# A change to a kernel

A Trainium2 kernel in raw Bass. Each change is traced through the code before it is run; then its result is given, and at the end why.

## The inputs

From the reference program:

~~~python
D_MODEL = 2048
BATCH = 1
SEQ = 256
DEPTH = 2
N_MIXERS = 4
HEAD_DIM = 128
N_HEADS = D_MODEL // HEAD_DIM
N_KV_HEADS = 4
GROUP = N_HEADS // N_KV_HEADS
INNER = N_HEADS * HEAD_DIM
KV_WIDTH = N_KV_HEADS * HEAD_DIM
IDX_HEADS = 16
IDX_DIM = 64
DSA_TOPK = 256
MOBA_BLOCK = 256
MOBA_TOPK = 3
RET_HEADS = 8
RET_QK_DIM = D_MODEL // RET_HEADS
RET_V_DIM = 2 * RET_QK_DIM
RET_INNER = RET_HEADS * RET_V_DIM
RET_CHUNK = 128
Q_BLOCK = 128
ROPE_THETA = 10000.0
EPS = 1e-6
NEG = -1e30
A_WIDTHS = (INNER, KV_WIDTH, KV_WIDTH, INNER, IDX_HEADS * IDX_DIM, IDX_DIM, IDX_HEADS)
B_WIDTHS = (INNER, KV_WIDTH, KV_WIDTH, INNER)
C_WIDTHS = (RET_HEADS * RET_QK_DIM, RET_HEADS * RET_QK_DIM, RET_INNER, RET_INNER)
D_WIDTHS = (INNER, INNER, INNER, INNER, N_HEADS)
DEPTH_2 = 1
NSA_HEADS = 8
NSA_KV_HEADS = 2
NSA_GROUP = NSA_HEADS // NSA_KV_HEADS
NSA_DIM = NSA_HEADS * HEAD_DIM
NSA_KV_DIM = NSA_KV_HEADS * HEAD_DIM
CMP_BLOCK = 32
CMP_STRIDE = 16
SEL_BLOCK = 64
SEL_TOPK = 16
def setup_inputs(seed=0):
    out = dict(first_inputs(seed))
    for name, value in second_inputs(seed + 1).items():
        if name != "x":
            out[name + "_2"] = value
    return out
def setup_inputs(seed=0):
    import zlib
    import numpy as np
    out = dict(_drawn_inputs(seed))
    spreads = {}
    factors = {'a_norm': 2.769,
     'a_q_norm': 8.0,
     'a_k_norm': 8.0,
     'b_norm': 8.0,
     'b_q_norm': 8.0,
     'b_k_norm': 8.0,
     'norm1_w_2': 17.15,
     'dn_norm_w_2': 60.224,
     'cmp_pe_k_2': 200.0,
     'cmp_pe_v_2': 200.0,
     'norm2_w_2': 31.648,
     'norm_f_w_2': 21.952,
     'cmp_w1_k_2': 14.158,
     'cmp_w2_k_2': 14.779,
     'cmp_w1_v_2': 4.279,
     'cmp_w2_v_2': 3.425}
    for name, (base, spread) in spreads.items():
        noise = np.random.default_rng([zlib.crc32(name.encode()), seed]).standard_normal(out[name].shape)
        drawn = base * np.exp(spread * noise) if base else spread * noise
        out[name] = __import__('jax').numpy.asarray(drawn.astype(out[name].dtype))
    for name, factor in factors.items():
        out[name] = (out[name] * factor).astype(out[name].dtype)
    return out
~~~

## The kernel

This version passes the check below. Parts that the changes do not touch are left out, as marked.

~~~python
from collections import namedtuple
from contextlib import ExitStack
import itertools
import numpy as np
import concourse.bass as bass
from concourse import mybir
F32 = mybir.dt.float32
F32R = mybir.dt.float32r
U16 = mybir.dt.uint16
ALU = mybir.AluOpType
ACT = mybir.ActivationFunctionType
AX = mybir.AxisListType
P = 128
T = 256
TB = T // P
D = 2048
CH = 512
QK = 4
HK = 2
NC_D = D // CH
NH, NKV, HD = 16, 4, 128
GRP = NH // NKV
# ... lines 23 to 26 left out
REMOVED = -3e38
N2 = 8
NC2 = (T - 32) // 16 + 1
DH = 8
PH = 2
# ... lines 32 to 39 stand in the diff
RAW_BY_DMA = ((0, 0), (0, 1), (0, 2), (1, 0), (1, 1))
HQ = 4
LEVELS = 7
BK, BLOCK_LEVELS = 32, 5
PADC = 32
# ... lines 45 to 56 left out
def shape_constants():
    out = {"identity": np.eye(P)}
    q, s = np.arange(P)[:, None], np.arange(T)[None, :]
    out["causal"] = np.concatenate([np.where(s[:, :P] <= q, 0, NEG), np.where(s <= q + P, 0, NEG)], 1)
    for name, w in (("", HD), ("_index", ID)):
        inv = np.float32(10000.0) ** (-np.arange(0, w, 2, dtype=np.float32) / np.float32(w))
        ang = np.arange(T, dtype=np.float32)[:, None] * inv[None, :]
        blocks = lambda a: a.reshape(TB, P, w).transpose(1, 0, 2).reshape(P, TB * w)
        out["cos" + name] = blocks(np.concatenate([np.cos(ang), np.cos(ang)], 1))
        out["sin" + name] = blocks(np.concatenate([-np.sin(ang), np.sin(ang)], 1))
# ... lines 67 to 81 left out
ON_ONE = {
# ... lines 83 to 90 left out
    "dve_pair_out": "gate_taken up_taken pair_joined join_step",
# ... lines 92 to 99 left out
class Signals:
# ... lines 101 to 115 left out
    def at(self, name, *key):
        sem = self.sem(name)
        if self.told is None:
            return sem, 1
# ... lines 120 to 133 stand in the diff
            tokens, source, room = f"gate and up {part}", "x.d", "d"
        elif ch.xs == "H":
            tokens, source, room = f"down {part}", f"h{part}.d", "d"
        else:
            tokens, source, room = ch.name[0], {"a": "go.a", "b": "go.b", "c": "mx.c"}[ch.name[0]], ch.name[0]
        place = place_of(ch)
        blocks.append(Block(ch.first + 2 * place, ch, tokens, source, order_of(ch)[place], room))
    return blocks
def weight_plan():
    chunks, at = [], 0
    def add(name, parts, taker, quads=4, row0=0, k0=0, xs="X", fresh=None, tiles=QK):
        nonlocal at
        chunks.append(Chunk(name, at, quads, parts, sum(p[2] for p in parts), row0, k0, xs, fresh, taker, tiles))
        at += quads
    one = lambda w, col, width=CH: [(w, col, width)]
    for l in "ab":
        w, o, x = l + "_w_in", l + "_w_out", "x." + l
        if l == "a":
            add("a.i0", one(w, INDEX_COL), "act", fresh=x)
            add("a.i1", one(w, INDEX_COL + CH), "act")
            add("a.kw", one(w, INDEX_COL + IH * ID, ID + IH), "act", quads=1, tiles=D // P)
        add(l + ".k", one(w, 2048), "act", fresh=x if l == "b" else None)
        add(l + ".v", one(w, 2560), "act")
        for g in range(NKV):
# ... lines 158 to 166 stand in the diff
            add(f"c.{n}{i}", one(w, DN_COL + c * DH * HD + i * CH), "act", fresh="x.c" if n + str(i) == "q0" else None)
            if n + str(i) == "q0":
                add("c.nar", [(w, GATE_COL, 3 * N2), (w, AB_COL, 2 * DH)], "act", quads=1, tiles=D // P)
    for i in range(2):
        add(f"c.z{i}", one(w, Z_COL + i * CH), "act")
    for i in range(3):
        add(f"c.kv{i}", one(w, KV_COL + i * CH), "act")
    for i in range(2):
        add(f"c.nq{i}", one(w, Q_COL + i * CH), "act")
    for i in range(8):
        add(f"c.mg{i}", one(w, MERGE_COL + i * CH), "act")
    for c in range(NC_D):
# ... lines 179 to 186 stand in the diff
            add(f"d.gu{j}", one("w_ffn_gate_2", j * CH), "pair", quads=8, fresh="x.d" if j == 0 else None)
        add(f"d.p{p}c01", one("w_ffn_down_2", 0), "both", quads=2 * n, row0=done * CH, xs="H", fresh=f"h{p}.d")
        if p < len(FF_PARTS) - 1:
            add(f"d.p{p}c23", one("w_ffn_down_2", 2 * CH), "both", quads=2 * n, row0=done * CH, xs="H")
        else:
            for c in (2, 3):
                add(f"d.p{p}c{c}", one("w_ffn_down_2", c * CH), "dve", quads=n, row0=done * CH, xs="H")
        done += n
    return chunks
def side_plan(chunks):
    by = {c.name: c for c in chunks}
    starts = {}
    def begin(visit, *task):
        starts.setdefault(visit, []).append(task)
    first = lambda n: 4 * by[n].first
    after = lambda n: 4 * (by[n].first + by[n].quads)
    begin(0, "second_turn")
    for c in range(2, NC_D):
        begin(4 * c - 6, "turn", "x.a", c)
    for c in range(NC_D):
        begin(8 + c, "squares", "a", c)
    begin(11, "roots", "a")
# ... lines 209 to 213 left out
    for l in "ab":
        begin(after(l + ".k"), "keys", l)
        for g in range(NKV):
            begin(after(f"{l}.q{g}"), "queries", l, g)
            begin(after(l + ".q0") + 6 + 24 * g + (g >= 2), "attend", l, g)
            begin(after(f"{l}.g{g}"), "gate", l, g)
        for c in range(3):
            begin(after(f"{l}.g{c}") + 2, "halves", "go." + l, c)
            begin(first(l + ".g3") + 4 * (c + 1), "joined", "go." + l, c)
        begin(after(l + ".g3") + 1, "halves", "go." + l, 3)
        begin(after(l + ".g3") + 8, "joined", "go." + l, 3)
# ... lines 225 to 234 stand in the diff
        begin(after(before + ".o3") + 7, "joined", "x." + l, 3)
    begin(after("c.nar") + 1, "narrow", "c.nar")
    begin(after("c.nar") + 4, "dn_gates")
    for c, n in enumerate("qkv"):
# ... lines 239 to 259 left out
    for c in range(2):
        begin(first("c.mg7") + 4 * (c + 1), "turn", "on.c", c)
        begin(first("c.mg7") + 4 * (c + 3), "turn", "od.c", c)
    begin(after("c.mg7"), "merge_gates")
    for c in range(NC_D):
# ... lines 265 to 296 left out
def memory(nc, ctx):
    M = Names()
    sb = lambda name, shape, dt=F32: ctx.enter_context(nc.sbuf_tensor(name, shape, dt))[tuple(slice(0, n) for n in shape)]
    M.X = sb("X", [P, TB, D])
    XH, XL = sb("XH", [P, D // P, T], F32R), sb("XL", [P, D // P, T], F32R)
    M.W = [sb(f"W{i}", [P, QK, CH]) for i in range(3)]
    M.WH = [sb(f"WH{i}", [P, QK, CH], F32R) for i in range(3)]
    M.WL = [sb(f"WL{i}", [P, QK, CH], F32R) for i in range(2)]
    bank = lambda name: ctx.enter_context(nc.psum_tensor(name, [P, CH], F32))
    M.ACC = [bank(f"ACC{t}") for t in range(TB)]
    M.TP = [bank(f"TP{i}") for i in range(2)]
    M.banks = ctx.enter_context(nc.psum_tensor("SCPV", [P, 4, CH], F32))[:, :, :]
    M.SC, M.PV = [M.banks[:, i, :] for i in range(2)], [M.banks[:, 2 + i, :] for i in range(2)]
    M.consts = sb("consts", [P, CONST_COLS])
    c = lambda n: M.consts[:, CONST_AT[n][0]:CONST_AT[n][1]]
    by_block = lambda n: c(n).rearrange("p (t w) -> p t w", t=TB)
    M.ident, M.causal = c("identity"), c("causal")
    M.cos, M.sin, M.cos_i, M.sin_i = by_block("cos"), by_block("sin"), by_block("cos_index"), by_block("sin_index")
    M.gains = sb("gains", [P, 4, D // P])
    M.ss, M.rs = sb("sums_of_squares", [P, 5, NC_D, TB]), sb("reciprocal_roots", [P, 5, TB])
    M.sq8, M.NM, M.SUM = sb("head_squares", [P, 16]), sb("maxima", [P, GRP, TB]), sb("denominators", [P, GRP, TB])
    M.rq = [sb(f"query_roots{g}", [P, TB, GRP]) for g in range(2)]
    M.small = sb("small_tables", [P, 8, TB * DH])
    M.NAR = sb("narrow", [P, TB, NAR])
    M.dn_norms, roots = sb("delta_norms", [P, 2, 8]), sb("root_steps", [P, 116])
    M.root_of, M.root_room, n = {}, {}, 0
    for name, size in dict(norm=TB, keys=8, queries=8, dn0=8, dn1=8, dn_out=16).items():
        M.root_of[name], M.root_room[name], n = roots[:, n:n + size], roots[:, n + size:n + 2 * size], n + 2 * size
    early = ExitStack()
    A = early.enter_context(nc.sbuf_tensor("arena", [P, 22720], F32))
    def cut(at, *shape):
        n = 1
        for d in shape:
            n *= d
        assert at + n <= 22720
        flat = A[:, at:at + n]
        names = "abcd"[:len(shape)]
        return flat if len(shape) == 1 else flat.rearrange(f"p ({' '.join(names)}) -> p {' '.join(names)}", **dict(zip(names, shape)))
    M.G = [cut(1024 * i, TB, CH) for i in range(2)]
    M.QI, M.QIT = cut(0, TB, IH * ID), cut(2048, IH // 2, T)
    M.K, M.KT, M.V, M.Q = cut(4096, TB, CH), cut(5120, NKV, T), cut(6144, TB, CH), cut(7168, TB, D)
    M.TM, M.SQ = cut(11264, 2 * CH), cut(12288, 2 * CH)
    own_att = lambda at: (cut(at, GRP, T), [cut(at + 1024 + 384 * i, 3 * P) for i in range(2)], [cut(at + 1792 + 384 * i, 3 * P) for i in range(2)],
                          [cut(at + 2560 + 384 * i, 3 * P) for i in range(2)])
    M.att = own_att(13312)
    M.REL, M.SCORE, M.MASK = [cut(16640 + 384 * i, 3 * P) for i in range(4)], cut(18176, 3 * P), cut(18560, 3 * P)
    M.NT = {"a.kw": cut(6144, T), "c.nar": cut(12288, T)}
    M.KW, M.KI, M.WI, M.KIT, M.TOP = cut(18944, TB, ID + IH), cut(21200, TB, 2, 2 * ID), cut(19360, TB, IH), cut(21712, 2, T), cut(19648, TB, 8)
    M.tables = cut(19664, 4, TB, HD)
    M.QKG = cut(20688, 2, 2, HD)
    M.YT = [cut(1024 * c, HQ, T) for c in range(3)]
    M.m4 = []
    for spare in (12288, 9216):
        room = [3072 + 512 * n for n in range(12)] + [spare + 512 * n for n in range(5)]
# ... lines 351 to 355 left out
        for n, at in dict(TB=room[11], PB=room[11] + 256, LB=room[16], MB=room[16] + 256, SB=room[10]).items():
            m[n] = cut(at, TB, HQ, BK)
        M.m4.append(m)
    M.dn_squares = cut(9216, TB, DH * HD)
    M.RAW = [cut(9216 + 1024 * c, TB, CH) for c in range(3)]
    M.RAW_TURNED = [cut(9216 + 1024 * c, QK, T) for c in range(3)]
    M.RAW_HALVES = cut(17408, 1024).bitcast(U16).rearrange("p (u t w) -> p u t w", u=2, t=TB)
    M.RAW_CROSSED = cut(18432, 1024).bitcast(U16).rearrange("p (n q) -> p n q", q=P)
    M.KV = cut(12288, TB, 6 * 2 * HD)
    M.OD, M.ZG = cut(15360, TB, DH * HD), cut(17408, TB, DH * HD)
    dn = {}
    at = 19456
    for n, size in dict(ones=P, tri=P, lower=P, levels=2 * P, blocks=P, small=6 * BK, conv=24 * 4, dt=DH, alog=DH).items():
        dn[n], at = cut(at, size), at + size
    M.dn, M.dn_consts = dn, cut(19456, 6 * P + 6 * BK)
    M.TM3 = cut(20848, 1024)
    M.MG0, M.MG1 = cut(0, TB, D), cut(9216, TB, D)
    M.HT, M.quarters = [cut(i * HD, HD) for i in range(2)], cut(2 * HD, 2 * NC2)
    M.W1, M.BL = cut(4096, 32, HD), cut(8192, 32, PADC)
    M.att3 = own_att(4096)
    M.BD, M.CP, M.CPT = cut(7424, 2, HQ, HD), cut(8448, TB, P), cut(8704, TB, P)
    M.Q2, M.KC = cut(9216, TB, N2 * HD), cut(11264, 4, T)
    M.ON = cut(17408, TB, N2 * HD)
    M.KS, M.KCT, M.GV4 = cut(19456, 4, T), cut(20480, 2 * PADC), cut(20544, 2 * P)
    M.CW, M.MC, M.NG = cut(21872, 2, HD + 32), cut(22192, TB * HQ * PADC + HQ + TB), cut(22454, HD)
    M.H1, M.GB = [cut(22582 + 30 * j, 2 * NC2) for j in range(2)], cut(22642, 3, TB, N2)
    M.GBS, M.CS = cut(22690, TB, HQ), cut(22698, TB * HQ)
    M.PROBS, M.PROBS_TURNED = cut(13312 + 1792, 6 * P), cut(13312 + 2560, 6 * P)
    M.PROB_HALVES = cut(16640, 6 * P).bitcast(U16).rearrange("p (u w) -> p u w", u=2)
    M.PROBS_CROSSED = cut(16640 + 6 * P, 6 * P).bitcast(U16).rearrange("p (n q) -> p n q", q=P)
    pair = lambda at: (cut(at, 1024), cut(at + 1024, 1024))
    rooms = {l: pair(2048) for l in "ab"} | {"c": pair(7168)}
    early.close()
# ... lines 389 to 395 stand in the diff
    SG, H = [sb(f"SG{i}", [P, TB, CH]) for i in range(2)], [sb(f"H{i}", [P, TB, CH]) for i in range(2)]
    M.SG, M.H = SG, H
    HH, HL = sb("HH", [P, D // P, T], F32R), sb("HL", [P, D // P, T], F32R)
    M.NF = sb("final_gain", [P, D])
    M.WL.append(sb("WL2", [P, QK, CH], F32R))
    late = [sb(f"turning{i}", [P, 1024]) for i in range(3)]
    rooms["d"] = (late[0], late[1])
    form_hi, form_lo = sb("form_hi", [P, 4, HK, P], F32R), sb("form_lo", [P, 4, HK, P], F32R)
    third = sb("third_combination", [P, HK, CH])
    two = M.NF.rearrange("p (n k w) -> p n k w", n=2, k=HK)
# ... lines 406 to 417 stand in the diff
                "mx": [cut(at, QK, T) for at in (4096, 5120, 6144, 4096)], "x.d": [cut(at, QK, T) for at in (5120, 6144, 4096, 5120)],
                "h": [late[2].rearrange("p (k q) -> p k q", k=QK)] * 4}
    M.hi, M.lo = {"X": XH, "H": HH}, {"X": XL, "H": HL}
    return M
def sp_program(K):
    nc, M, a, at, did = K.nc, K.M, K.a, K.at, K.did
    sp = nc.sync
    def cross(key, c):
        own, crossed = M.HALVES[K.room(key)], M.CROSSED[K.room(key)]
        sp.wait_ge(*at("low_halves", key, c))
        sp.wait_ge(*at("high_halves", key, c))
# ... lines 429 to 439 left out
    for visit in sorted(K.starts):
        for name, *args in K.starts[visit]:
            if name == "halves":
                crossings.setdefault((visit + 1) // 4 + 4, []).append((visit, cross, args))
            if name == "dn_raw":
                crossings.setdefault((visit + 1) // 4 + 4, []).append((visit, cross_raw, args))
            if name == "attend":
                for p in range(GRP // 2):
                    at_visit = visit + PROBS_SPLIT + 6 * p
                    crossings.setdefault((at_visit + 1) // 4 + 4, []).append((at_visit, cross_probs, args + [p]))
    for ch in K.chunks:
        for q in range(ch.quads):
# ... lines 452 to 457 left out
            if n - 3 in K.block_at:
                sp.wait_ge(*at("combined", K.block_at[n - 3], 4))
# ... lines 460 to 462 left out
            place = 0
            second = {"pair": [("w_ffn_up_2", *ch.parts[0][1:])], "both": [(ch.parts[0][0], ch.parts[0][1] + CH, CH)]}
            for w, col, width in second[ch.taker] if ch.taker in second and q % 2 else ch.parts:
                src = a[w][0][row:row + ch.tiles * P, col:col + width].rearrange("(k p) n -> p k n", p=P)
                if ch.tiles != QK:
                    for half in range(2):
                        ks = slice(half * ch.tiles // 2, (half + 1) * ch.tiles // 2)
                        sp.dma_start(tiles_of(M.W[n % 3], ch, half)[:, :, place:place + width], src[:, ks, :]).then_inc(*did(f"weights_landed{n % 3}", n, place, half, by=16))
# ... lines 471 to 477 left out
                sp.dma_start(M.W[n % 3][:, :, place:place + width], src).then_inc(*did(f"weights_landed{n % 3}", n, place, by=16))
# ... lines 479 to 485 left out
def pe_program(K):
    nc, M, at, did = K.nc, K.M, K.at, K.did
# ... lines 488 to 528 left out
    def heads_attended(l, g, QT, PT, kt, vt):
        for i in range(GRP + 2):
# ... lines 531 to 545 left out
            if i >= 2:
# ... lines 547 to 552 left out
                MM(PV[b][:, HD:2 * HD], PT[b][:, 2 * P:3 * P], vt(1), start=False, stop=True).then_inc(*did("outputs_multiplied", l, g, h))
# ... lines 554 to 558 left out
        return (M.att if l in "ab" else M.att3)[2]
    def attend(l, g):
# ... lines 561 to 567 left out
        for offset in range(3, PROBS_READ + 8):
# ... lines 569 to 576 left out
            if 0 <= p < GRP // 2 and rest < 2:
# ... lines 578 to 582 left out
                MM(PV[b][:, HD:2 * HD], PT[b][:, 2 * P:3 * P], v(1), start=False, stop=True).then_inc(*did("outputs_multiplied", l, g, h))
# ... lines 584 to 654 left out
    def dn(i):
        m, banks, y = M.m4[i], M.banks, M.YT
        block = lambda c, h, t: y[c][:, h, t * P:(t + 1) * P]
# ... lines 658 to 897 left out
    def two_chunks(ch, visit, taken):
        hi, lo, order, place = M.hi[ch.xs], M.lo[ch.xs], order_of(ch), place_of(ch)
        for i, x in enumerate(order):
            if i == place:
                visit = seven_products(ch, x, visit, ends=i == len(order) - 1)
                continue
            for c in range(2):
                n = ch.first + 2 * i + c
                WH, WL = M.WH[n % 3], M.WL[K.pair(n)]
                for half in range(QK // HK):
                    pe.wait_ge(*at("weights_rest", n, half))
                    if ch.fresh and c == 0:
                        pe.wait_ge(*at("turned", ch.fresh, 2 * x + half))
                    for t in range(TB):
                        if i == 0 and half == 0:
                            if c == 0:
                                pe.wait_ge(*at(*taken[t], t))
                            else:
                                wait_empty(f"SC{t}")
# ... lines 917 to 923 stand in the diff
                        ins.then_inc(*did("multiplied", n, half, t))
                        sides_of(tasks, K.starts, visit, live)
                        visit += 1
        for t in range(TB):
            emptied[f"SC{t}"] = ("up_taken", int(ch.name[4:]), t) if ch.taker == "pair" else ("acc_taken_dve", ch.name[:-2] + ch.name[-1], t)
        return visit
    def seven_products(ch, x, visit, ends):
        b, hi, lo = K.block_at[ch.first + 2 * place_of(ch)], M.hi[ch.xs], M.lo[ch.xs]
        block = K.blocks[b]
        g, u = block.quad, block.quad + 1
        tokens = lambda a, t, k: a[:, QK * x + k:QK * x + k + HK, t * P:(t + 1) * P]
        A11, A12, A22 = [(tokens(hi, t, k), tokens(lo, t, k)) for t, k in ((0, 0), (0, HK), (1, HK))]
        form_hi, form_lo = M.FORMS[block.room]
        S1, S2, S3, S4 = [(form_hi[:, i], form_lo[:, i]) for i in range(4)]
        weights = lambda n, half: (M.WH[n % 3][:, half * HK:(half + 1) * HK, :], M.WL[K.pair(n)][:, half * HK:(half + 1) * HK, :])
        def product(out, form, w, first, last):
            nonlocal visit
            for k in range(HK):
                MM(out, form[0][:, k, :], w[0][:, k, :], start=first and k == 0, stop=False)
                MM(out, form[0][:, k, :], w[1][:, k, :], start=False, stop=False)
                ins = MM(out, form[1][:, k, :], w[0][:, k, :], start=False, stop=last and k == HK - 1)
            sides_of(tasks, K.starts, visit, live)
            visit += 1
            return ins
        if ch.fresh:
            for half in range(2):
                pe.wait_ge(*at("turned", ch.fresh, 2 * x + half))
# ... lines 951 to 956 left out
        pe.wait_ge(*at("forms_made", block.tokens))
# ... lines 958 to 977 left out
    visit, taken = 0, [None] * TB
    for ch in K.chunks:
# ... lines 980 to 1016 left out
        if ch.taker in ("pair", "both"):
            visit = two_chunks(ch, visit, taken)
            taken = [("gate_taken", int(ch.name[4:])) if ch.taker == "pair" else ("acc_taken_dve", ch.name[:-1])] * TB
            continue
        for q in range(ch.quads):
            n, last = ch.first + q, q == ch.quads - 1
            WH, WL = M.WH[n % 3], M.WL[K.pair(n)]
            for half in range(QK // HK):
                pe.wait_ge(*at("weights_rest", n, half))
                if ch.fresh:
                    pe.wait_ge(*at("turned", ch.fresh, 2 * q + half))
# ... lines 1028 to 1042 left out
def act_program(K):
    nc, M, a, at, did = K.nc, K.M, K.a, K.at, K.did
# ... lines 1045 to 1072 left out
    def halves(key, c):
# ... lines 1074 to 1076 left out
        A(own[:, 0], x[:, :, :, 0], ACT.Copy).then_inc(*did("low_halves", key, c))
# ... lines 1078 to 1082 left out
        if key[:2] == "go" and c in (1, 2):
            act.wait_ge(*at("queries_roped", key[3], NKV - 1))
        A(K.joined(key, c, 0), crossed[:, 0:TB * QK, :].rearrange("p (t k) q -> p k t q", t=TB), ACT.Copy).then_inc(*did("low_joined", key, c))
        yield
    def joined(key, c):
# ... lines 1088 to 1093 left out
        if gain is None:
            A(hi[:, k:k + QK, :], whole, ACT.Copy).then_inc(*did("turned_hi", key, 2 * c + 1))
# ... lines 1096 to 1100 left out
    def squares(l, c):
# ... lines 1102 to 1115 left out
    def roots(l):
# ... lines 1117 to 1172 left out
    def attend(l, g):
        yield from queries_turned(l, g, M.att[0])
        def store(h):
            act.wait_ge(*at("outputs_multiplied", l, g, h))
# ... lines 1177 to 1342 left out
        A(M.sq8, M.sq8, ACT.Exp, scale=-0.5).then_inc(*did("dn_out_roots"))
# ... lines 1344 to 1401 left out
    def take(ch, t):
        l, name = ch.name[0], ch.name[2:]
        if ch.tiles != QK:
            if t == 1:
                act.wait_ge(*at("multiplied", ch.first, 1, 1))
# ... lines 1407 to 1440 left out
        act.wait_ge(*at("multiplied", ch.first + ch.quads - 1, 1, t))
        A(out, acc, f, scale=s).then_inc(*did("acc_taken_act", ch.name, t))
    def round_up(n, half):
        ch = K.chunk_of[n]
        if n == 0:
            act.wait_ge(*at(("first_weights_landed", "weights_landed0")[half], 0, 0, half))
        elif half == 0:
            act.wait_ge(*at(f"weights_landed{n % 3}", n, ch.width - ch.parts[-1][2], *(() if ch.tiles == QK else (1,))))
        if n >= 3:
            act.wait_ge(*at("multiplied", n - 3, half, 1))
        if n - 1 in K.block_at and half == 0:
            b = K.block_at[n - 1]
            act.wait_ge(*at("combined", b, 1))
            A(tiles_of(M.WH[n % 3], ch, 0), M.COMBO[K.blocks[b].room][1], ACT.Copy).then_inc(*did("weights_rounded", n, 0))
            return
        A(tiles_of(M.WH[n % 3], ch, half), tiles_of(M.W[n % 3], ch, half), ACT.Copy).then_inc(*did("weights_rounded", n, half))
    def round_combination(b, i, n, half, free):
        act.wait_ge(*at("combined", b, i))
        act.wait_ge(*at("product", b, free))
        A(M.WH[n % 3][:, half * HK:(half + 1) * HK, :], M.COMBO[K.blocks[b].room][i], ACT.Copy).then_inc(*did("combination_rounded", b, i))
    def product_copied(b):
        block = K.blocks[b]
        if block.chunk.taker == "pair":
# ... lines 1464 to 1466 left out
            if b and K.blocks[b - 1].chunk.taker == "both":
                act.wait_ge(*at("join_step", b - 1, 7))
            to = M.SG[j % 2][:, 1, :]
        else:
            act.wait_ge(*at("forms_made", block.tokens))
            if b and K.blocks[b - 1].tokens == block.tokens:
                act.wait_ge(*at("join_step", b - 1, 7))
# ... lines 1474 to 1490 left out
        for half, _ in enumerate(turn("x.a", n)):
# ... lines 1492 to 1494 left out
    live, visit = [], 0
    for ch in K.chunks:
# ... lines 1497 to 1519 left out
    for t in range(TB):
        act.wait_ge(*at("acc_taken_dve", f"d.p2c{NC_D - 1}", t))
        A(K.square_room[:, t, :], M.X[:, t, (NC_D - 1) * CH:], ACT.Square, accum_out=M.ss[:, 4, NC_D - 1, t:t + 1]).then_inc(*did("last_squares", t))
# ... lines 1523 to 1532 left out
def dve_program(K):
    nc, M, at, did = K.nc, K.M, K.at, K.did
# ... lines 1535 to 1549 left out
    def halves(key, c):
# ... lines 1551 to 1553 left out
        V.tensor_copy(own[:, 1], x[:, :, :, 1]).then_inc(*did("high_halves", key, c))
# ... lines 1555 to 1559 left out
        V.tensor_copy(K.joined(key, c, 1), crossed[:, TB * QK:, :].rearrange("p (t k) q -> p k t q", t=TB)).then_inc(*did("high_joined", key, c))
        yield
    def joined(key, c):
# ... lines 1563 to 1575 left out
    def roots(l):
# ... lines 1577 to 1579 left out
        sums, room = M.root_of["norm"], M.root_room["norm"]
# ... lines 1581 to 1584 left out
        refine(sums, M.rs[:, i, :], room, "norm", l).then_inc(*did("reciprocal_roots", l))
# ... lines 1586 to 1599 left out
    def refine(x, y, room, *key):
        TT(room, y, y, ALU.mult).then_inc(*did("refined", 0, *key))
        dve.wait_ge(*at("refined", 0, *key))
        STT(room, room, -0.5, x, ALU.mult, ALU.mult).then_inc(*did("refined", 1, *key))
# ... lines 1604 to 1618 left out
    def keys(l):
        yield
        dve.wait_ge(*at("keys_squared", l))
        sums, room = M.root_of["keys"], M.root_room["keys"]
# ... lines 1623 to 1628 left out
        refine(sums, M.sq8[:, 0:8], room, "keys", l).then_inc(*did("key_roots", l))
# ... lines 1630 to 1637 left out
    def queries(l, g):
# ... lines 1639 to 1641 left out
        sums, room = M.root_of["queries"], M.root_room["queries"]
# ... lines 1643 to 1648 left out
        refine(sums, rq, room, "queries", l, g).then_inc(*did("query_roots", l, g))
# ... lines 1650 to 1694 left out
    def gate(l, g):
        dve.wait_ge(*at("acc_taken_act", f"{l}.g{g}", 1))
        dve.wait_ge(*at("outputs_taken", l, g, GRP - 1))
# ... lines 1698 to 1705 left out
    def index():
# ... lines 1707 to 1717 left out
        blocks = ((0, slice(0, P)), (1, slice(P, 3 * P)))
# ... lines 1719 to 1826 left out
    def dn(i):
# ... lines 1828 to 1853 left out
        def widened(t):
            dve.wait_ge(*at("dn_block_solved", i, BLOCK_LEVELS - 1))
            TT(m["R"][t], m["L"][t], over_heads(levels[:, 0, :]), ALU.mult)
            TT(m["S"][t].rearrange("p h (b w) -> p h b w", w=BK), m["SB"][:, t].unsqueeze(2).to_broadcast([P, HQ, 4, BK]),
               M.dn["blocks"].rearrange("p (b w) -> p b w", w=BK).unsqueeze(1).to_broadcast([P, HQ, 4, BK]), ALU.mult).then_inc(*did("dn_solved", i, t, BLOCK_LEVELS - 1))
# ... lines 1859 to 1930 left out
    def dn_out():
# ... lines 1932 to 1935 left out
        sums, room = M.root_of["dn_out"], M.root_room["dn_out"]
# ... lines 1937 to 1943 left out
        refine(sums, M.sq8, room, "dn_out").then_inc(*did("dn_out_inverse"))
# ... lines 1945 to 2001 left out
    def nsa_attend(g):
# ... lines 2003 to 2029 left out
        for b in (1, 2):
            def store(h):
                if b == 1 and h == 0:
                    dve.wait_ge(*at("compressed_stored", g, 1))
                dve.wait_ge(*at("outputs_multiplied", "c", (g, b), h))
# ... lines 2035 to 2050 left out
        dve.wait_ge(*at("final_gain_landed"))
        dve.wait_ge(*at("squares_summed", "f", c))
        x = M.X[:, :, c * CH:(c + 1) * CH]
        TT(x, x, M.NF[:, c * CH:(c + 1) * CH].unsqueeze(1).to_broadcast([P, TB, CH]), ALU.mult).then_inc(*did("gained", c))
        yield
# ... lines 2056 to 2062 stand in the diff
        l, name = ch.name[0], ch.name[2:]
        acc = M.ACC[t][:, 0:ch.width]
        if t == 0 and K.room_of(ch.name):
            dve.wait_ge(*at(*K.room_of(ch.name)))
        if name[0] == "u" and l == "c" and t == 0:
            dve.wait_ge(*at("merge_gated", int(name[2]) + 4 * (name[1] == "d")))
        dve.wait_ge(*at("multiplied", ch.first + ch.quads - 1, 1, t))
# ... lines 2070 to 2077 left out
    def rest(n, half):
        ch = K.chunk_of[n]
# ... lines 2080 to 2082 left out
        raw = M.COMBO[K.blocks[K.block_at[n - 1]].room][1] if n - 1 in K.block_at and half == 0 else tiles_of(M.W[n % 3], ch, half)
        TT(tiles_of(M.WL[K.pair(n)], ch, half), raw, tiles_of(M.WH[n % 3], ch, half).bitcast(F32), ALU.subtract).then_inc(*did("weights_rest", n, half))
    def forms(b):
        block, tokens = K.blocks[b], K.blocks[b].tokens
        xs, ks, room = block.chunk.xs, slice(QK * block.slice, QK * (block.slice + 1)), M.FORM_ROOM[block.room]
        hi, lo = M.FORMS[block.room]
        whole, sums = room.rearrange("p (n k w) -> p n k w", n=2, k=QK)[:, 0], room.rearrange("p (n i k w) -> p n i k w", n=2, i=4, k=HK)[:, 1]
        a11, a12, a21, a22 = [whole[:, k:k + HK, t * P:(t + 1) * P] for t in range(TB) for k in (0, HK)]
        dve.wait_ge(*at("turned", block.source, 2 * block.slice + 1))
# ... lines 2092 to 2101 stand in the diff
        TT(whole, M.hi[xs][:, ks, :].bitcast(F32), M.lo[xs][:, ks, :].bitcast(F32), ALU.add).then_inc(*did("form_step", tokens, 0))
        dve.wait_ge(*at("form_step", tokens, 0))
        TT(sums[:, 0], a21, a22, ALU.add).then_inc(*did("form_step", tokens, 1))
        TT(sums[:, 2], a11, a21, ALU.subtract).then_inc(*did("form_step", tokens, 2))
        dve.wait_ge(*at("form_step", tokens, 1))
        TT(sums[:, 1], sums[:, 0], a11, ALU.subtract).then_inc(*did("form_step", tokens, 3))
        dve.wait_ge(*at("form_step", tokens, 3))
        TT(sums[:, 3], a12, sums[:, 1], ALU.subtract).then_inc(*did("form_step", tokens, 4))
        dve.wait_ge(*at("form_step", tokens, 4))
        V.tensor_copy(hi, sums).then_inc(*did("form_step", tokens, 5))
        dve.wait_ge(*at("form_step", tokens, 5))
        TT(lo, sums, hi.bitcast(F32), ALU.subtract).then_inc(*did("forms_made", tokens))
    def combine(b, i):
        g, u, combo = K.blocks[b].quad, K.blocks[b].quad + 1, M.COMBO[K.blocks[b].room]
        B11, B21, B12, B22 = [M.W[n % 3][:, half * HK:(half + 1) * HK, :] for n in (g, u) for half in range(2)]
        if i == 1:
            dve.wait_ge(*at(f"weights_landed{g % 3}", g, 0))
            dve.wait_ge(*at(f"weights_landed{u % 3}", u, 0))
            dve.wait_ge(*at("forms_made", K.blocks[b].tokens))
# ... lines 2121 to 2128 left out
    def combination_rest(b, i):
        quad = K.blocks[b].quad
        n, half, free = {2: (quad, 0, 1), 4: (quad, 1, 2), 3: (quad + 1, 1, 3)}[i]
# ... lines 2132 to 2134 left out
        TT(M.WL[K.pair(n)][:, hs, :], M.COMBO[K.blocks[b].room][i], M.WH[n % 3][:, hs, :].bitcast(F32), ALU.subtract).then_inc(*did("combination_rest", b, i))
# ... lines 2136 to 2163 left out
    def last_product(j):
        sg, h = M.SG[j % 2], M.H[j % 2]
        dve.wait_ge(*at("multiplied", K.blocks[K.block_of_pair[j]].quad + 1, 1, 1))
# ... lines 2167 to 2170 left out
    def joins(b, steps):
        block, to = K.blocks[b], M.JOIN[K.blocks[b].tokens]
        g, u, col = block.quad, block.quad + 1, block.chunk.parts[0][1]
        x = lambda t, c: M.X[:, t, col + c * CH:col + (c + 1) * CH]
        first, second = to[:, 0, :], to[:, 1, :]
        for i in steps:
            if i == 0:
                dve.wait_ge(*at("product_copied", b))
                ins = TT(x(0, 0), first, x(0, 0), ALU.add)
            if i == 1:
                dve.wait_ge(*at("multiplied", g, 0, 1))
                dve.wait_ge(*at("join_step", b, 0))
                ins = TT(first, TP[1][:, :], first, ALU.add)
            if i == 2:
                dve.wait_ge(*at("multiplied", u, 0, 1))
                dve.wait_ge(*at("join_step", b, 1))
                ins = TT(second, PV[1][:, :], first, ALU.add)
            if i == 3:
                dve.wait_ge(*at("join_step", b, 2))
# ... lines 2190 to 2192 left out
            if i == 5:
                dve.wait_ge(*at("multiplied", u, 1, 1))
                ins = TT(first, TP[0][:, :], first, ALU.add)
            if i == 6:
                dve.wait_ge(*at("join_step", b, 4))
                ins = TT(x(1, 1), TP[0][:, :], x(1, 1), ALU.add)
            if i == 7:
                dve.wait_ge(*at("join_step", b, 5))
                ins = TT(x(1, 0), first, x(1, 0), ALU.add)
# ... lines 2202 to 2211 stand in the diff
        if where == (-1, 0, 1):
            combine(b, 3)
        if where == (0, 0, 0):
            combine(b, 4)
            combination_rest(b, 2)
        if where == (0, 0, 1):
            if j is not None:
# ... lines 2219 to 2221 left out
        if where == (0, 1, 0):
            if j is not None:
# ... lines 2224 to 2226 left out
        if where == (1, 0, 0):
            if j is not None:
# ... lines 2229 to 2231 left out
        if where == (1, 1, 0):
            if j is not None:
# ... lines 2234 to 2236 left out
        if where == (2, 0, 0) and j is None:
            joins(b, (7,))
    def final(t):
        sums, root = M.root_of["norm"][:, t:t + 1], M.rs[:, 4, t:t + 1]
        for c in range(NC_D - 1):
# ... lines 2242 to 2253 left out
    tasks = dict(turn=turn, halves=halves, joined=joined, roots=roots, tables=tables, keys=keys, queries=queries, attend=attend, gate=gate, index_rope=index_rope, index=index,
# ... lines 2255 to 2257 left out
    for n in range(2):
        for half, _ in enumerate(turn("x.a", n)):
            rest(n, half)
    live, visit, owed = [], 0, None
    for ch in K.chunks:
        for q in range(ch.quads):
            n = ch.first + q
            for half in range(2):
                for t in range(TB):
                    if q == ch.quads - 1 and half == 1 and ch.taker == "dve":
                        take(ch, t)
                        if ch is K.chunks[-1]:
                            final(t)
                    if ch.taker == "both" and q >= ch.quads - 2 and half == 1:
                        both_taken(ch, q % 2, t)
                    sides_of(tasks, K.starts, visit, live)
# ... lines 2274 to 2280 stand in the diff
                owed = (n + 2, half) if n + 2 < K.n_quads else None
    assert not live
def pool_program(K):
    nc, M, a, at, did = K.nc, K.M, K.a, K.at, K.did
    pool = nc.gpsimd
    def probs_turned(l):
        whole, turned = M.PROBS.bitcast(U16).rearrange("p (w u) -> p w u", u=2), M.PROBS_TURNED.bitcast(U16).rearrange("p (n u) -> p n u", u=2)
        for g in range(NKV):
            for p in range(GRP // 2):
# ... lines 2290 to 2294 left out
                if p:
                    pool.wait_ge(*at("outputs_multiplied", l, g, 2 * p - 1))
                elif g:
                    pool.wait_ge(*at("outputs_multiplied", l, g - 1, GRP - 1))
# ... lines 2299 to 2304 left out
    pool.wait_ge(*at("queries_roped", "b", NKV - 1))
# ... lines 2306 to 2315 left out
    for i, c in RAW_BY_DMA:
# ... lines 2317 to 2323 left out
        for u in range(2):
            ins = pool.tensor_copy(turned[:, :, :, :, u], M.RAW_CROSSED[:, TB * QK * u:TB * QK * (u + 1), :].rearrange("p (t k) q -> p k t q", t=TB))
# ... lines 2326 to 2330 left out
    pool.wait_ge(*at("combination_rest", len(K.blocks) - 1, 3))
    pool.dma_start(M.NF, a["norm_f_w_2"].partition_broadcast(P)).then_inc(*did("final_gain_landed", by=16))
def program(nc, a, out, told):
    with ExitStack() as ctx:
        S = Signals(nc, ctx, told)
        M = memory(nc, ctx)
        K = Names()
        K.nc, K.M, K.a, K.out, K.at, K.did = nc, M, a, out, S.at, S.did
        K.chunks = weight_plan()
        K.starts = side_plan(K.chunks)
        K.chunk_of = {c.first + q: c for c in K.chunks for q in range(c.quads)}
        K.n_quads = len(K.chunk_of)
# ... lines 2343 to 2348 stand in the diff
        K.square_room = M.SG[1]
        K.dn_out_room = M.dn_squares
        K.dn_sq = lambda s, c: M.TM3[:, s * CH:(s + 1) * CH] if c == 0 else (M.m4[0]["VB"][1], M.m4[0]["KD"])[s].rearrange("p h w -> p (h w)")
        wide = lambda x: lambda c: x[:, :, c * CH:(c + 1) * CH]
        K.turned = {"x.a": (wide(M.X), lambda c: (f"x_landed{c}",)),
# ... lines 2354 to 2356 left out
                    "go.a": (wide(M.Q), lambda c: ("gated", "a", c)),
                    "go.b": (wide(M.Q), lambda c: ("gated", "b", c)),
                    "on.c": (wide(M.ON), lambda c: ("outputs_taken", "c", (c, 2), GRP - 1)),
                    "od.c": (wide(M.OD), lambda c: ("dn_out_done",)),
                    "mx.c": (wide(M.MG0), lambda c: ("mixed", c))}
        done = 0
        for p, n in enumerate(FF_PARTS):
            K.turned[f"h{p}.d"] = (lambda c, done=done: M.H[(done + c) % 2], lambda c, done=done: ("acc_taken_dve", f"d.u{done + c}", 1))
            done += n
        K.gain_of = lambda key: M.gains[:, "abcd".index(key[2]), :] if key[0] == "x" else None
        K.xs_of = lambda key: "H" if key[0] == "h" else "X"
        K.k0_of = lambda key: 8 if key == "od.c" else 0
        K.rotated = lambda key: {"keys": ("keys_roped",), "queries": ("queries_roped",), "index": ("index_rotated",), "nsa": ("nsa_roped",),
                                 "nsa_queries": ("nsa_queries_roped",)}[key[0]] + key[1:]
        K.room = lambda key: key[-1] if key[0] == "h" else {"go.a": "a", "x.b": "a", "go.b": "b", "x.c": "b"}.get(key, "c")
        K.joined = lambda key, c, half=None: joined_of(M, key, c, half)
        order = [(key, c) for key in BY_DMA for c in BY_DMA[key]]
        K.turned_before = lambda key, c: order[order.index((key, c)) - 1] if order[0] != (key, c) else None
        K.joined_before, K.operand_read = joined_before, lambda key, c: operand_read(K.chunks, key, c)
        K.constant_root = HD ** -0.5
        K.room_of = room_of
# ... lines 2378 to 2382 left out
        assert told is None or told == S.value
    return S.value
def joined_of(M, key, c, half):
    whole = M.JOINED[key if key == "x.d" else key.split(".")[0].rstrip("012")][c]
    if half is None:
        return whole
    return whole.bitcast(U16).rearrange("p k (t q u) -> p k t q u", t=TB, u=2)[:, :, :, :, half]
def joined_before(key, c):
    if key[0] == "h":
        return (key, 2 * c - 1) if c else None if key == "h0.d" else ("h0.d", 7) if key == "h1.d" else ("h1.d", 7)
    same = {("go.a", 3): ("go.a", 0), ("x.b", 1): ("go.a", 1), ("go.b", 1): ("x.b", 1),
            ("go.b", 3): ("go.b", 0), ("x.c", 1): ("go.b", 1), ("mx.c", 3): ("mx.c", 0), ("x.d", 0): ("mx.c", 1),
# ... lines 2395 to 2401 stand in the diff
    l, rest = name[0], name[2:]
    if l in "ab" and rest[0] == "g" and int(rest[1]) >= 2:
        return "gated", l, int(rest[1]) - 2
    if l == "b" and rest[0] == "g":
# ... lines 2406 to 2412 left out
    if l == "d" and rest[0] == "u" and int(rest[1:]) >= 2:
        j = int(rest[1:]) - 2
        p = 0 if j < 4 else 1 if j < 8 else 2
        return "low_halves", f"h{p}.d", j - (0, 4, 8)[p]
    return None
def laid_out(inputs):
# ... lines 2419 to 2423 left out
    for n in ("w_in_2", "w_up_nsa_2", "w_up_dn_2", "w_o_2", "w_ffn_gate_2", "w_ffn_up_2", "w_ffn_down_2", "dt_bias_2", "a_log_2",
# ... lines 2425 to 2430 left out
    out["qk_gains"] = np.concatenate([a[l + n][0] for l in "ab" for n in ("_q_norm", "_k_norm")])
# ... lines 2432 to 2444 left out
~~~

## The check

Each version is built for the chip and then run in the instruction-level simulator with its race detector on. The run must end, and the outputs must be finite and agree with the reference within bounds. A version can fail by a data race, a semaphore race, a deadlock, NaN or inf, wrong values, a read of memory that it has not written, or a refusal by the build. The simulator fills memory that was never written with NaN and refuses most reads of bytes that still belong to an earlier tile. The race detector takes semaphore waits and drains, with what follows from them, as order. Queue order serves between TensorE's matmuls and transposes, except in the row-tile case below; on another engine it does not order a compute instruction's write after an earlier compute instruction's read, whatever the distance. It also counts as data races, when nothing orders them, two engines on one PSUM bank and 32-partition quadrant, reads included; two matmuls from different row tiles of one tiling mode into one bank and quadrant; and two Pool instructions in which different Q7 cores both read or both write the same 16 partitions, the cores being counted from each operand's start partition. A wait on an engine's compute instruction covers its earlier compute instructions. Most reads of SBUF or PSUM bytes last written under another tensor's name are refused, padding included.

## Change 1, to the kernel above

~~~diff
--- before.py
+++ after.py
@@ -32,8 +32,7 @@
 F_FF = 5632
 FF_PARTS = (4, 4, 3)
 FF_STARTS = (0, 4, 8)
-ORDERS = {"pair": (0, 1, 2, 3), "both": {3: (0, 1, 2), 4: (0, 2, 1, 3)}}
-PLACES = {"pair": 3, "both": {3: 1, 4: 2}}
+WITH_BLOCK = ("c.o23", "d.p0c23", "d.p1c23")
 WARM = (10, 22)
 BY_DMA = {key: range(NC_D) for key in ("go.a", "x.b", "go.b", "x.c", "mx.c", "x.d")} | {"h0.d": range(4), "h1.d": range(4), "h2.d": range(3)}
 PROBS_SPLIT, PROBS_READ = 8, 17
@@ -120,14 +119,14 @@
         return sem, self.told[(name,) + key]
 Chunk = namedtuple("Chunk", "name first quads parts width row0 k0 xs fresh taker tiles")
 def order_of(ch):
-    return ORDERS["pair"] if ch.taker == "pair" else ORDERS["both"][ch.quads // 2]
+    return (0, 2, 1, 3) if ch.name in WITH_BLOCK else tuple(range(ch.quads // 2))
 def place_of(ch):
-    return PLACES["pair"] if ch.taker == "pair" else PLACES["both"][ch.quads // 2]
+    return 3 if ch.taker == "pair" else 2 if ch.name in WITH_BLOCK else None
 Block = namedtuple("Block", "quad chunk tokens source slice room")
 def block_plan(chunks):
     blocks, part = [], 0
     for ch in chunks:
-        if ch.taker not in ("pair", "both"):
+        if ch.taker == "both" and ch.name not in WITH_BLOCK or ch.taker not in ("pair", "both"):
             continue
         if ch.taker == "pair":
             part = sum(int(ch.name[4:]) >= start for start in FF_STARTS) - 1
@@ -158,9 +157,8 @@
             add(f"{l}.q{g}", one(w, g * CH), "act")
         for g in range(NKV):
             add(f"{l}.g{g}", one(w, 3072 + g * CH), "act")
-        add(f"{l}.o01", one(o, 0), "both", quads=8, fresh="go." + l)
-        for c in (2, 3):
-            add(f"{l}.o{c}", one(o, c * CH), "dve")
+        for c in range(NC_D):
+            add(f"{l}.o{c}", one(o, c * CH), "dve", fresh="go." + l if c == 0 else None)
     w = "w_in_2"
     for i in range(2):
         for n, c in (("q", 0), ("k", 1), ("v", 2)):
@@ -179,8 +177,7 @@
         add(f"c.un{c}", one("w_up_nsa_2", c * CH), "dve", quads=2, fresh="on.c" if c == 0 else None)
         add(f"c.ud{c}", one("w_up_dn_2", c * CH), "dve", quads=2, k0=8, fresh="od.c" if c == 0 else None)
     add("c.o01", one("w_o_2", 0), "both", quads=8, fresh="mx.c")
-    for c in (2, 3):
-        add(f"c.o{c}", one("w_o_2", c * CH), "dve")
+    add("c.o23", one("w_o_2", 2 * CH), "both", quads=8)
     done = 0
     for p, n in enumerate(FF_PARTS):
         for j in range(done, done + n):
@@ -225,10 +222,19 @@
         if l == "a":
             begin(after("a.g0"), "tables", "b")
     for before, l in (("a", "b"), ("b", "c"), ("c", "d")):
+        if before == "c":
+            for n in ("c.o01", "c.o23"):
+                for c in range(2):
+                    begin(after(n) - 4 + 5 * c, "squares", l, int(n[-2]) + c)
+                    begin(after(n) - 4 + 8 * c, "halves", "x." + l, int(n[-2]) + c)
+            for c, visit in enumerate((first("c.o23") + 9, first("c.o23") + 25, after("c.o23") + 3, after("c.o23") + 11)):
+                begin(visit, "joined", "x." + l, c)
+            begin(after("c.o23") + 2, "roots", l)
+            continue
         for c in range(NC_D):
-            begin(after(f"{before}.o{c}") if c > 1 else after(f"{before}.o01") + c, "squares", l, c)
+            begin(after(f"{before}.o{c}"), "squares", l, c)
         for c in range(3):
-            begin(after(f"{before}.o2") + 1 if c > 1 else after(f"{before}.o01") + 1 + 8 * c, "halves", "x." + l, c)
+            begin(after(f"{before}.o{c}") + 1, "halves", "x." + l, c)
             begin(first(before + ".o3") + 4 * (c + 1), "joined", "x." + l, c)
         begin(after(before + ".o3"), "halves", "x." + l, 3)
         begin(after(before + ".o3") + 1, "roots", l)
@@ -389,7 +395,7 @@
     between, at = {}, 0
     with ExitStack() as middle:
         here = lambda name, shape, dt=F32: middle.enter_context(nc.sbuf_tensor(name, shape, dt))[tuple(slice(0, n) for n in shape)]
-        for forms_at in (5120, 17408):
+        for forms_at in (17408,):
             here(f"before{forms_at}", [P, forms_at - at])
             between[forms_at] = here(f"form_hi{forms_at}", [P, 4, HK, P], F32R), here(f"form_lo{forms_at}", [P, 4, HK, P], F32R)
             at = forms_at + 2048
@@ -406,12 +412,12 @@
     M.COMBO = {"d": {1: two[:, 0], 2: two[:, 1], 3: third, 4: two[:, 0]}}
     M.FORMS = {"d": (form_hi, form_lo)}
     M.FORM_ROOM = {"d": M.NF}
-    for l, forms_at, combos_at in (("a", 5120, 7168), ("b", 5120, 7168), ("c", 17408, 9216)):
+    for l, forms_at, combos_at in (("c", 17408, 9216),):
         M.FORMS[l] = between[forms_at]
         first, second, third = [cut(combos_at + 1024 * i, HK, CH) for i in range(3)]
         M.COMBO[l] = {1: first, 2: second, 3: third, 4: first}
         M.FORM_ROOM[l] = cut(combos_at, D)
-    M.JOIN = {l: cut(at, TB, CH) for l, at in (("a", 10240), ("b", 10240), ("c", 12288))} | {"down 0": M.SG[0], "down 1": M.SG[0], "down 2": M.SG[1]}
+    M.JOIN = {l: cut(at, TB, CH) for l, at in (("c", 12288),)} | {"down 0": M.SG[0], "down 1": M.SG[0], "down 2": M.SG[1]}
     M.HALVES = {l: r[0].bitcast(U16).rearrange("p (u t w) -> p u t w", u=2, t=TB) for l, r in rooms.items()}
     M.CROSSED = {l: r[1].bitcast(U16).rearrange("p (n q) -> p n q", q=P) for l, r in rooms.items()}
     M.JOINED = {"go": [cut(at, QK, T) for at in (4096, 11264, 12288, 4096)], "x": [cut(at, QK, T) for at in (16640, 11264, 13312, 14336)],
@@ -917,7 +923,7 @@
                         out = (M.ACC, SC)[c][t][:, :]
                         for k in range(half * HK, (half + 1) * HK):
                             hx, lx = hi[:, QK * x + k, t * P:(t + 1) * P], lo[:, QK * x + k, t * P:(t + 1) * P]
-                            last = k == QK - 1 and (i == len(order) - 1 or (i == len(order) - 2 == place - 1 and c == t == 1))
+                            last = k == QK - 1 and (i == len(order) - 1 or (ch.taker == "pair" and i == place - 1 and c == t == 1))
                             MM(out, hx, WH[:, k, :], start=i == 0 and k == 0, stop=False)
                             MM(out, hx, WL[:, k, :], start=False, stop=False)
                             ins = MM(out, lx, WH[:, k, :], start=False, stop=last)
@@ -2056,7 +2062,8 @@
     def both_taken(ch, c, t):
         col = ch.parts[0][1] + c * CH
         dve.wait_ge(*at("multiplied", ch.first + ch.quads - 2 + c, 1, t))
-        dve.wait_ge(*at("join_step", K.block_at[ch.first + 2 * place_of(ch)], 7))
+        if place_of(ch) is not None:
+            dve.wait_ge(*at("join_step", K.block_at[ch.first + 2 * place_of(ch)], 7))
         x = M.X[:, t, col:col + CH]
         TT(x, (M.ACC, SC)[c][t][:, :], x, ALU.add).then_inc(*did("acc_taken_dve", ch.name[:-2] + ch.name[-2 + c], t))
     def take(ch, t):
@@ -2092,10 +2099,6 @@
         if b:
             dve.wait_ge(*at("combination_rest", b - 1, 3))
             dve.wait_ge(*at("multiplied", K.blocks[b - 1].quad + 1, 1, 1))
-        if block.room in "ab":
-            dve.wait_ge(*at("outputs_multiplied", block.room, NKV - 1, GRP - 1))
-            dve.wait_ge(*at("low_halves", "go." + block.room, NC_D - 1))
-            dve.wait_ge(*at("high_halves", "go." + block.room, NC_D - 1))
         if block.room == "c":
             dve.wait_ge(*at("mixed", NC_D - 1))
             dve.wait_ge(*at("transposed", "on.c", 3))
@@ -2202,10 +2205,7 @@
             ins.then_inc(*did("join_step", b, i))
     def block_work(b, q, half, t):
         ch, where = K.blocks[b].chunk, (q - 2 * place_of(K.blocks[b].chunk), half, t)
-        first = not any(other.tokens == K.blocks[b].tokens for other in K.blocks[:b])
         j = int(ch.name[4:]) if ch.taker == "pair" else None
-        if first and where == (-2, 0, 0):
-            forms(b)
         if where == (-1, 0, 0):
             combine(b, 1)
             combine(b, 2)
@@ -2274,7 +2274,9 @@
                     visit += 1
                     if t == 0 and owed:
                         rest(*owed)
-                    if ch.taker in ("pair", "both"):
+                    if n in K.forms_at and half == 0 and t == 0:
+                        forms(K.forms_at[n])
+                    if ch.taker in ("pair", "both") and place_of(ch) is not None:
                         block_work(K.block_at[ch.first + 2 * place_of(ch)], q, half, t)
                     if q == 0 and half == 0 and t == 0 and ch.first - 2 in K.gated_after:
                         gated(K.gated_after[ch.first - 2], 1)
@@ -2343,6 +2345,9 @@
         K.blocks = block_plan(K.chunks)
         K.block_at = {block.quad: b for b, block in enumerate(K.blocks)}
         K.block_of_pair = {int(block.chunk.name[4:]): b for b, block in enumerate(K.blocks) if block.chunk.taker == "pair"}
+        first_of = {block.tokens: b for b, block in reversed(list(enumerate(K.blocks)))}
+        ahead = lambda block: 2 if block.tokens == "gate and up 0" else 4 if block.chunk.taker == "pair" else 7
+        K.forms_at = {K.blocks[b].quad - ahead(K.blocks[b]): b for b in first_of.values()}
         K.gated_after = {K.blocks[b].quad: j for j, b in K.block_of_pair.items()}
         K.pair = lambda n: 2 if n == K.n_quads - 1 else n % 2
         K.width_of = {c.name: c.width for c in K.chunks}
@@ -2395,7 +2400,7 @@
             ("x.d", 1): ("mx.c", 2), ("x.d", 2): ("mx.c", 3), ("x.d", 3): ("x.d", 0)}.get((key, c))
     return (same[0], 2 * same[1] + 1) if same else None
 def operand_read(chunks, key, c):
-    name, q = {"go.a": ("a.g3", c), "x.b": ("a.o3", c), "go.b": ("b.g3", c), "x.c": ("b.o3", c), "mx.c": (("c.un3", "c.ud3")[c // 2], c % 2), "x.d": ("c.o3", c),
+    name, q = {"go.a": ("a.g3", c), "x.b": ("a.o3", c), "go.b": ("b.g3", c), "x.c": ("b.o3", c), "mx.c": (("c.un3", "c.ud3")[c // 2], c % 2), "x.d": ("c.o23", (1, 4, 3, 7)[c]),
                "h0.d": (None, 0), "h1.d": ("d.p0c23", 7), "h2.d": ("d.p1c23", 7)}[key]
     return ("multiplied", next(ch.first for ch in chunks if ch.name == name) + q, 1, 1) if name else None
 def room_of(name):
~~~

### Trace

1. Hunks in order.
- Constants and `order_of`/`place_of`: blocks survive in pair chunks and in `c.o23`, `d.p0c23`, `d.p1c23`; others return None.
- `block_plan`: skips block-less "both" chunks.
- Weight plan: `a`/`b` get four `dve` chunks `o0..o3`; `c.o2`, `c.o3` become `c.o23` of 8 quads.
- Side plan: new visits for `x.b`, `x.c`, `x.d`.
- Memory: the 5120 forms and rooms `a`, `b` of FORMS, COMBO, JOIN go.
- PE `last`; `both_taken`; `forms` waits; `block_work`; DVE loop; `K.forms_at`; `operand_read` for `x.d`.

2. Weight numbering. `a` and `b` had 8+4+4 quads, now 4×4; `c` had 8+4+4, now 8+8. All stay 16, so `n % 3`, `K.pair(n)` and `n_quads - 1` are unmoved.

3. Does a block-less "both" accumulate correctly? For `c.o01` the order is (0,1,2,3), place None, so `if i == place` never fires. Start is at i=0, k=0; stop at `i == len(order) - 1`. For `d.p2c01` the order is (0,1,2), with stop at i=2. For pair chunks the old test `i == len(order) - 2 == place - 1` held at i=2, place 3; the new one holds there too. For `c.o23` i=3 follows the block and stops all four banks. Flags agree.

4. Which bank is freed by which name? After `c.o01`, `taken` is `("acc_taken_dve", "c.o0")` and SC empties by `ch.name[:-2] + ch.name[-1]` = "c.o1". `both_taken` emits "c.o"+"0" and "c.o"+"1". `c.o23` gives "c.o2", "c.o3". Each name has a writer.

5. Does `both_taken` lose an order? Without a block, no join writes X, and `place_of(ch) is not None` guards the wait. In `c.o23` the block is q=4,5; `joins(b, (7,))` is at where (2,0,0), q=6 half 0, and `both_taken` starts at q=6 half 1, with its join wait kept.

6. `K.forms_at`. With f = first quad of `c.o23`, its block is f+4 and forms run at f−3, which is `c.o01` q=5. They wait on `turned` ("mx.c", 3), which PE needed at q=2,3. Room 9216 is MG1, covered by `mixed`; 17408 is ON, covered by `transposed` on.c 3. Some further waits in 2092 to 2101 are only context partly printed. This block is b=0, so `if b` skips; no earlier block exists to guard against.

7. Later forms. `gate and up 0`: block at A+6 (A = first quad of `d.gu0`), forms at A+4. `gate and up 1`: `d.gu4` first+2. `down 0`: `d.p0c01` q=5. Can NF be rewritten while the prior block still reads combinations? `combination_rest` (b−1, 3) and `multiplied` quad+1 are waited. For `down 0` the prior block is `d.gu3`, whose second quad is `d.p0c01` first−1, five quads back. The source is slice 1, `turned` h0.d 3, already used by PE at q=2,3. No cycle.

8. NF at `gate and up 0` may lie over JOIN "c" in the reused arena; the exact offset depends on allocation. The DVE reads of JOIN end at join_step 7, which `both_taken` waits on before `c.o23` is finished. DVE queue order is not needed.

9. JOIN "down 0" is SG[0]. ACT's `product_copied` drops its join wait because the preceding tokens differ. Could it overwrite SG[0] while `gated(2)` reads? It waits `forms_made`, which comes later on DVE than that read; a wait on an engine's compute instruction covers its earlier compute instructions. Closed.

10. `operand_read` for `x.d`: (1,4,3,7). `c.o23` uses slice 0 in q0,1, slice 2 in q2,3, slice 1 in the block q4,5, slice 3 in q6,7. Suspicion: slice 1 waits on q=4, half 1, yet the block ends with q=5. Which products read XH directly? A11, A12, A22; the S forms live in their own buffers. `combination_rest` maps 2→(quad,0), 4→(quad,1), 3→(quad+1,1), and combination 1 sits at (quad+1,0). Products 1, 2, 3 free the halves that held B11, B21, B22.

11. Reading the joins: after (g,0,1) TP[1] is added into both later sums, which fits S2; PV[1] after (u,0,1) enters the (0,1) and (1,1) side, S1; TP[0] after (u,1,1) enters x(1,1) and x(1,0), S3. What remains for g half 1 is combination 4 with A22. So the last direct read of slice 1 is the product that signals (g,1,1), exactly q=4. The product lines 958 to 977 are left out, but the printed joins agree with this. `forms` read XH and XL earlier, before `forms_made`, which PE awaits.

12. `x.d` visits. Halves 0 start at 4f−4, in q=7 of `c.o01`; column 0 was taken in q=6. Halves 1 at 4f+4 follow q=7's takes at 4f−2, 4f−1. For `c.o23` the same holds at 4A−4 and 4A+4. Squares 3 at 4A+1 precede roots at 4A+2.

13. Can SP's crossings stall weights? Key (visit+1)//4+4. Halves 0: f+3. Halves 1: f+5. Halves 2: A+3. Halves 3: A+5. `joined` 0 at 4f+9 needs the crossing at f+3, which only follows loads through f+2, fed by quads up to f−1. Combine 1 at q=3 (visit 4f+12) needs quad f+5 landed; before it SP crosses halves 1, needing work from visits 4f+4 and the crossed room, released by `x.d` 0 by about 4f+9. No cycle. `joined` 3 at 4A+11 keeps the old gap of 7 from its halves, and its key moved by the same four visits. Forms at A+4, visit 4A+16, come after.

14. JOINED for `x.d`: 5120, 6144, 4096, 5120, with `joined_before` mx.c 1, 2, 3 and x.d 0 by address, matching. Squares scratch SG[1] may share bytes with MG0, whose last readers precede `turned` mx.c, then PE, then `acc_taken_dve`.

15. `a` and `b`. `a.o0` carries fresh "go.a"; later chunks need no new wait, as PE is ordered. `x.b` halves at after(`o{c}`)+1 (column 3 at after(`o3`)) follow each take; joined 0..2 fall in `o3`, whose quad c `operand_read` names ("a.o3", c). x.b 1 at 11264 waits go.a 1. x.c 0 at 16640 lies on PROB_HALVES and PROBS_CROSSED, whose DMA and Pool readers precede `outputs_multiplied`, hence `b.o0`. Deleted forms and joins had no printed waiter left.

16. Final gain: Pool waits `combination_rest` of the last block, now `d.gu10`. No later forms or combinations touch NF, so the early load is safe.

17. ACT's chunk loop (1497 to 1519) and PE 980 to 1016 are left out; how they look up blocks for a None place cannot be seen.

18. Weighing: no printed line yields a fault. The riskiest new access is the write of XH slice 1 for `x.d` after `multiplied` (f+4, 1, 1), closed by that signal belonging to combination 4's A22 product. The forecast is a pass, with residual doubt over the unseen ACT loop.

Verdict before the run: it passes the check (chance of passing: 80 in 100).

### Result

The version passed the check. It also gave the right result on a Trainium2 chip.

## Why change 1 passed

A near version deadlocked:

~~~text
DeadlockException: Deadlock detected!
simulate(): machine quiescent with 7 timeline(s) still parked — deadlock:
  Core 0: DVE waits for an instruction of its own.
  Core 0: DVE is stuck at I-19750 (EventSemaphore, just before kernel.py:2105): turned (Sem124) is 62 and must be >= 64. DVE I-19765 (TensorScalarPtr, kernel.py:1579) would add 1, but comes 9 instructions after this wait, on the same engine; 23 more instructions would add to it.
[cut]
~~~

From that version to this one:

~~~diff
--- before.py
+++ after.py
@@ -226,7 +226,7 @@
             for n in ("c.o01", "c.o23"):
                 for c in range(2):
-                    begin(after(n) + c, "squares", l, int(n[-2]) + c)
-                    begin(after(n) + 1 + 8 * c, "halves", "x." + l, int(n[-2]) + c)
-            for c, visit in enumerate((first("c.o23") + 9, first("c.o23") + 25, after("c.o23") + 8, after("c.o23") + 16)):
+                    begin(after(n) - 4 + 5 * c, "squares", l, int(n[-2]) + c)
+                    begin(after(n) - 4 + 8 * c, "halves", "x." + l, int(n[-2]) + c)
+            for c, visit in enumerate((first("c.o23") + 9, first("c.o23") + 25, after("c.o23") + 3, after("c.o23") + 11)):
                 begin(visit, "joined", "x." + l, c)
             begin(after("c.o23") + 2, "roots", l)
~~~

The tightest place is in DVE's own program. `forms` for "gate and up 0" waits on `turned` for `block.source` at `2 * block.slice + 1`, which is ("x.d", 7) since a pair chunk's place is 3. DVE itself raises that signal in the `joined` task, which spreads over visits.

Let A be the first quad of `d.gu0`. The block is quad A+6, and `ahead` is 2 for these tokens, so `K.forms_at` fires at visit 4A+16, just after that visit's `sides_of`.

The near version began the last `joined` at `after("c.o23") + 16`, the same visit, so its later parts stood behind the wait. The message fits. Eight signals for each of x.a, go.a, x.b, go.b, x.c, mx.c and x.d, plus four each for on.c and od.c, make 64. The count of 62 lacks column 3's two. The 24 still to come are those two plus 22 for the h keys.

Now `after("c.o23") + 11` gives `joined` six `sides_of` calls, visits 4A+11 to 4A+16, before the wait. The body of `joined` is partly left out; the run shows that six are enough. The original also made these forms at 4A+16, with `joined` begun at 4A+7.

The rule comes from the message and the code's order: an engine cannot pass a wait whose increment stands later in its own stream.

The trace in hindsight. The forecast was right. Step 13 came closest: it sets `joined` 3 at 4A+11 before "Forms at A+4, visit 4A+16". It neither names the wait on ("x.d", 7) nor counts the visits that `joined` needs, and step 18 ranks another access as riskiest. Step 7 is false in "five quads back": forms for "down 0" come at `d.p0c01` first+5 and the quad named is first−1, so it is six. Step 6 is false in calling the waits in 2092 to 2101 partly printed: the diff's hunk shows all ten lines. Steps 10 and 11 inferred the last read of slice 1 from joins, with the product lines left out; the pass supports `(1, 4, 3, 7)`. Step 17's doubt about unseen lookups is settled for this run and the chip run.

To carry over. When work with a wait is tied to a visit and the signal comes from a multi-visit task on the same engine, count the visits between the task's start and the wait, and check that every part of the task is issued first.
